# A change to a kernel

A Trainium2 kernel in Tile. Each change is traced through the code before it is run; then its result is given, and at the end why.

## The inputs

From the reference program:

~~~python
D_MODEL = 2048
BATCH = 1
SEQ = 256
DEPTH = 2
GRID_W = 64
CTX_LEN = 256
N_MIXERS = 3
HEAD_DIM = 128
N_HEADS = D_MODEL // HEAD_DIM
N_KV_HEADS = 4
GQA_GROUP = N_HEADS // N_KV_HEADS
Q_BLOCK = 128
ROPE_THETA = 10000.0
D_FF = -(-8 * D_MODEL // (3 * 256)) * 256
HYENA_EMB = 33
HYENA_ORDER = 64
HYENA_FAST_DECAY = 0.3
HYENA_SLOW_DECAY = 1.5
HYENA_TARGET = 1e-2
N_MOD = 6
NORM_EPS = 1e-6
F32 = jnp.float32
kernel_name = 'hybrid_hyena_shortconv_gqa_dit_trunk'
_drawn_inputs = setup_inputs
def setup_inputs(seed: int = 0) -> dict:
    key = jax.random.key(seed)
    n_a = len(range(0, DEPTH, N_MIXERS))
    n_b = len(range(1, DEPTH, N_MIXERS))
    n_c = len(range(2, DEPTH, N_MIXERS))
    keys = iter(jax.random.split(key, 40))
    def nrm(shape, scale):
        return jax.random.normal(next(keys), shape, F32) * scale
    d, f = D_MODEL, D_FF
    qkv_cols = (N_HEADS + 2 * N_KV_HEADS) * HEAD_DIM
    return {
        'x': nrm((BATCH, SEQ, d), 1.0),
        'c': nrm((BATCH, d), 1.0),
        'ctx': nrm((BATCH, CTX_LEN, d), 1.0),
        'c_ctx': nrm((d,), 1.0),
        'norm1_g': 1.0 + nrm((DEPTH, d), 0.02),
        'norm2_g': 1.0 + nrm((DEPTH, d), 0.02),
        'w_mod': nrm((DEPTH, d, N_MOD * d), 0.5 * d ** -0.5),
        'b_mod': nrm((DEPTH, N_MOD * d), 0.02),
        'ffn_w_gate': nrm((DEPTH, d, f), d ** -0.5),
        'ffn_w_up': nrm((DEPTH, d, f), d ** -0.5),
        'ffn_w_down': nrm((DEPTH, f, d), f ** -0.5),
        'hy_w_in': nrm((n_a, d, 3 * d), d ** -0.5),
        'hy_b_in': nrm((n_a, 3 * d), 0.02),
        'hy_short_w': nrm((n_a, 3, 3 * d), 3 ** -0.5),
        'hy_short_b': nrm((n_a, 3 * d), 0.02),
        'hy_f_w1': nrm((n_a, HYENA_EMB, HYENA_ORDER), HYENA_EMB ** -0.5),
        'hy_f_b1': nrm((n_a, HYENA_ORDER), 0.1),
        'hy_f_w2': nrm((n_a, HYENA_ORDER, HYENA_ORDER), HYENA_ORDER ** -0.5),
        'hy_f_b2': nrm((n_a, HYENA_ORDER), 0.1),
        'hy_f_w3': nrm((n_a, HYENA_ORDER, HYENA_ORDER), HYENA_ORDER ** -0.5),
        'hy_f_b3': nrm((n_a, HYENA_ORDER), 0.1),
        'hy_f_w4': nrm((n_a, HYENA_ORDER, 2 * d), 0.01),
        'hy_f_freq': 1.0 + nrm((n_a, HYENA_ORDER), 0.02),
        'hy_skip': nrm((n_a, d), 1.0),
        'hy_w_out': nrm((n_a, d, d), d ** -0.5),
        'hy_b_out': nrm((n_a, d), 0.02),
        'sc_w_in': nrm((n_b, d, 3 * d), d ** -0.5),
        'sc_conv_w': nrm((n_b, 3, d), 3 ** -0.5),
        'sc_w_out': nrm((n_b, d, d), d ** -0.5),
        'at_w_qkv': nrm((n_c, d, qkv_cols), d ** -0.5),
        'at_q_g': 1.0 + nrm((n_c, HEAD_DIM), 0.02),
        'at_k_g': 1.0 + nrm((n_c, HEAD_DIM), 0.02),
        'at_w_o': nrm((n_c, d, d), d ** -0.5),
        'final_g': 1.0 + nrm((d,), 0.02),
    }
def setup_inputs(seed=0):
    import zlib
    import numpy as np
    out = dict(_drawn_inputs(seed))
    spreads = {}
    factors = {'norm1_g': 2.882,
     'norm2_g': 6.739,
     'hy_b_in': 3.446,
     'hy_short_b': 3.93,
     'hy_f_b1': 3.921,
     'hy_f_b2': 3.534,
     'hy_f_b3': 2.883,
     'hy_f_freq': 8.0,
     'hy_b_out': 45.847,
     'final_g': 8.09}
    for name, (base, spread) in spreads.items():
        noise = np.random.default_rng([zlib.crc32(name.encode()), seed]).standard_normal(out[name].shape)
        drawn = base * np.exp(spread * noise) if base else spread * noise
        out[name] = jnp.asarray(drawn.astype(out[name].dtype))
    for name, factor in factors.items():
        out[name] = (out[name] * factor).astype(out[name].dtype)
    return out
~~~

## The kernel

This version passes the check below. Parts that the changes do not touch are left out, as marked.

~~~python
# ... lines 1 to 5 stand in the diff
from concourse import mybir
from concourse.masks import make_identity
from concourse._compat import with_exitstack
F32 = mybir.dt.float32
F32R = mybir.dt.float32r
I32 = mybir.dt.int32
AF = mybir.ActivationFunctionType
ALU = mybir.AluOpType
P = 128
D = 2048
KT = D // P
T = 256
FF = 5632
NFA, NFB = 24, 20
G = 4
EPS = 1e-6
L_EMB = 33
L_ORD = 64
# ... lines 24 to 29 stand in the diff
PI2_1 = 6.28125
PI2_2 = 0.0019350051879882812
PI2_3 = 2.0 * math.pi - PI2_1 - PI2_2
_VEC = [
    ("n1g", 2 * KT), ("n2g", 2 * KT), ("bmod", 2 * 6 * KT), ("hbin", 3 * KT),
    ("hsw", 9 * KT), ("hsb", 3 * KT), ("hbo", KT), ("scw", 3 * KT), ("fg", KT),
]
NV = sum(n for _, n in _VEC)
VOFF = {}
_o = 0
for _n, _c in _VEC:
# ... lines 41 to 58 stand in the diff
    def S(shape, dt=F32, name="s"):
        return slot.tile(shape, dt, tag="slot", name=nm(name))
    def t1(name="t1", dt=F32):
        return tmp.tile([P, T], dt, tag="t1", name=nm(name))
    def t2(name="t2", dt=F32):
        return tmp.tile([P, 512], dt, tag="t2", name=nm(name), bufs=4)
    def ps(name="ps"):
        return psp.tile([P, 512], F32, tag="ps", name=nm(name))
# ... lines 67 to 72 left out
    nc.sync.dma_start(out=zT, in_=A["k_zT"])
    fw1 = cst.tile([L_EMB, L_ORD], F32, name="fw1")
    nc.sync.dma_start(out=fw1, in_=A["hy_f_w1"][0])
    fcol = cst.tile([P, 4], F32, name="fcol")
    nc.sync.dma_start(out=fcol, in_=A["f_cols"])
    fw2 = cst.tile([L_ORD, L_ORD], F32, name="fw2")
# ... lines 79 to 97 stand in the diff
    ones = cst.tile([P, P], F32, name="ones")
# ... lines 99 to 104 stand in the diff
        nc.tensor.matmul(pc, ones[0:1, :], crow[i // 2][:, (i % 2) * 512:(i % 2 + 1) * 512], start=True, stop=True)
        nc.scalar.activation(out=cb[:, i * 512:(i + 1) * 512], in_=pc, func=AF.Silu)
    NU = 4
    upad = []
    for i in range(NU):
        u = cst.tile([P, T + 2], F32, name=f"upad{i}")
# ... lines 111 to 116 left out
    macc, mval, msc = {}, {}, {}
    for l in range(2):
        for m in range(6):
            macc[l, m] = cst.tile([P, KT, 2], F32, name=f"macc{l}_{m}")
            mval[l, m] = cst.tile([P, KT], F32, name=f"mval{l}_{m}")
# ... lines 122 to 131 left out
    for kb in range(4):
        for m in (1, 0):
            for kt in range(4 * kb, 4 * kb + 4):
                for h in range(2):
                    fin = (kt == 4 * kb + 3 and h == 1)
                    mod_list.append((0, m, kt, h, (4 * kb, 4 * kb + 4) if fin else None))
    for l, ms in ((0, (2,)), (0, (4, 3)), (0, (5,)), (1, (1, 0)), (1, (2,)), (1, (4, 3)), (1, (5,))):
        for kb in range(4):
# ... lines 140 to 143 left out
    mod_pos = [0]
    def emit_mods(n):
        for _ in range(n):
            if mod_pos[0] >= len(mod_list):
                return
            l, m, kt, h, fin = mod_list[mod_pos[0]]
            mod_pos[0] += 1
            r = rawp.tile([P, 1024], F32, tag="raw", name=nm("mraw"))
            nc.sync.dma_start(out=r, in_=A["wm"][l, m, kt, h])
            nc.vector.scalar_tensor_tensor(
                out=r, in0=r, scalar=1.0, in1=cb[:, h * 1024:(h + 1) * 1024],
                op0=ALU.mult, op1=ALU.mult, accum_out=macc[l, m][:, kt, h:h + 1])
            if fin:
                mod_finish(l, m, *fin)
    def mods_through(n):
        emit_mods(max(0, n - mod_pos[0]))
    mod_end = {(e[0], e[1], e[2] // 4): i + 1 for i, e in enumerate(mod_list)}
    def need_mods(l, m, kb=3):
        mods_through(mod_end[l, m, kb])
    def split(dst_hi, dst_lo, src):
        nc.scalar.copy(out=dst_hi, in_=src)
        nc.vector.tensor_tensor(out=dst_lo, in0=src, in1=dst_hi.bitcast(F32), op=ALU.subtract)
    stream, spos, semit, ready = [], [0], [0], {}
# ... lines 167 to 179 stand in the diff
        emit_mods(n)
    bg = []
    def flush_bg():
        while bg:
            bg.pop(0)()
    def next_chunk():
        i = spos[0]
        spos[0] += 1
        while semit[0] < min(i + LA + 1, len(stream)):
# ... lines 189 to 193 left out
    def lin(pss, rhs, k0, k1, start, stop, hooks={}, w=T):
        for kc in range(k0, k1, 2):
            hi, lo = next_chunk()
            if (kc - k0) // 2 in hooks:
                hooks[(kc - k0) // 2]()
            for kk in range(2):
                xh, xl = rhs(kc + kk)
# ... lines 201 to 235 stand in the diff
        def add(self, x4):
            sq = S([P, 4, T], F32, "sq")
            nc.scalar.activation(out=sq, in_=x4, func=AF.Square)
            h = t2("sqh").rearrange("p (a b) -> p a b", a=2)
            nc.vector.tensor_tensor(out=h, in0=sq[:, 0:2, :], in1=sq[:, 2:4, :], op=ALU.add)
            if self.t is None:
                self.t = S([P, 2, T], F32, "ssacc")
                nc.vector.tensor_copy(out=self.t, in_=h)
            else:
# ... lines 245 to 256 stand in the diff
            kt = 4 * kb + j
# ... lines 258 to 263 stand in the diff
                                           in1=hi.bitcast(F32), op0=ALU.add, op1=ALU.subtract)
    def sin_layer(w, rhs, bcol, n):
        p = ps("pf")
        nc.tensor.matmul(p[:n, :T], w, rhs, start=True, stop=True)
        y = tmp.tile([n, T], F32, tag="t1", name=nm("fy"))
        nc.vector.tensor_scalar(out=y, in0=p[:n, :T], scalar1=fcol[:n, bcol:bcol + 1], scalar2=fcol[:n, 3:4],
                                op0=ALU.add, op1=ALU.mult)
        k = tmp.tile([n, T], F32, tag="t1", name=nm("fk"))
        nc.vector.tensor_scalar(out=k, in0=y, scalar1=1.0 / (2 * math.pi), scalar2=ROUND_MAGIC, op0=ALU.mult, op1=ALU.add)
        nc.vector.tensor_scalar(out=k, in0=k, scalar1=-ROUND_MAGIC, scalar2=None, op0=ALU.add)
        for c in (PI2_1, PI2_2, PI2_3):
            nc.vector.scalar_tensor_tensor(out=y, in0=k, scalar=-c, in1=y, op0=ALU.mult, op1=ALU.add)
        nc.vector.tensor_scalar(out=y, in0=y, scalar1=3.1415925, scalar2=-3.1415925, op0=ALU.min, op1=ALU.max)
# ... lines 277 to 283 stand in the diff
    def load_filter(b):
        w4 = S([P, 512], F32, "w4")
        nc.sync.dma_start(out=w4, in_=A["w4"][b])
        sk = tmp.tile([1, 512], F32, tag="t2", name=nm("skip"), bufs=4)
        nc.sync.dma_start(out=sk, in_=A["hy_skip"][0:1, b * 512:(b + 1) * 512])
        w4t.append(w4)
        skt.append(sk)
    def sin_task(i):
        if i == 0:
            st0["h"] = sin_layer(fw1, zT, 0, L_ORD)
        elif i == 1:
            st0["h"] = sin_layer(fw2, st0["h"], 1, L_ORD)
        else:
            h = sin_layer(fw3, st0["h"], 2, P)
            nc.gpsimd.memset(h[L_ORD:P, 0:1], 0.0)
            hn = cst.tile([P, T], F32, name="hneg")
# ... lines 300 to 316 stand in the diff
        for which in range(2):
# ... lines 318 to 324 stand in the diff
    def kspec_task(b, which):
        kt = S([P, 2, 512], F32, "Kspec")
        for j in range(2):
# ... lines 328 to 334 stand in the diff
        Kb[b].append(kt)
    def load_m():
# ... lines 337 to 358 stand in the diff
        return [ps() for _ in range(G)]
    a0 = getter(*acts0)
    part = {}
    def win_chunks(g, c0, c1):
        return [A["hw_in"][g, c] for c in range(c0, c1)]
    def stage1(g):
        def run():
            pss = four_ps()
            lin(pss, a0, 0, KB1, True, True)
            pt = S([P, 4, T], F32, "part")
            for n in range(G):
                nc.scalar.activation(out=pt[:, n, :], in_=pss[n][:, 0:T], func=AF.Identity, bias=V("hbin", g * 4 + n))
            part[g] = pt
        return run
    s1_groups = []
# ... lines 374 to 385 stand in the diff
        if b_ap is None:
            nc.scalar.activation(out=c, in_=u[:, 1:T + 1], func=AF.Copy, scale=w(1))
        else:
            nc.scalar.activation(out=c, in_=u[:, 1:T + 1], func=AF.Identity, scale=w(1), bias=b_ap)
        c2 = t1("cv2")
        nc.vector.scalar_tensor_tensor(out=c2, in0=u[:, 0:T], scalar=w(0), in1=c, op0=ALU.mult, op1=ALU.add)
        nc.vector.scalar_tensor_tensor(out=out_ap, in0=u[:, 2:T + 2], scalar=w(2), in1=c2, op0=ALU.mult, op1=ALU.add)
# ... lines 393 to 404 stand in the diff
                hconv(u, o[:, n, :], g * 4 + n)
                if dst is vx:
# ... lines 407 to 416 stand in the diff
                nc.scalar.activation(out=u[:, 1:T + 1], in_=pss[n][:, 0:T], func=AF.Identity, bias=V("hbin", g * 4 + n))
                hconv(u, o[:, n, :], g * 4 + n)
            x0c[g] = o
        return run
    def seg_T(b):
        def run():
            h, l = S([P, 2, 512], F32R, "vTh"), S([P, 2, 512], F32R, "vTl")
            for t in range(2):
                pt = ps("pT")
                for n in range(G):
                    nc.tensor.transpose(out=pt[:, n * P:(n + 1) * P], in_=vx[b][:, n, t * P:(t + 1) * P], identity=ident)
                split(h[:, t, :], l[:, t, :], pt)
            vT[b] = (h, l)
        return run
    def seg_D(b):
        def run():
            h, l = vT.pop(b)
            U = []
            for f in range(4):
                pu = ps("pU")
                which, j = f // 2, f % 2
                for t in range(2):
                    c0 = which * 512 + t * 256 + j * P
                    wh, wl = m_hi[:, c0:c0 + P], m_lo[:, c0:c0 + P]
# ... lines 441 to 447 left out
            for j in range(2):
                for which in range(2):
                    a, c = t2("ym"), t2("yn")
                    k1, k2 = (Kc, Ks) if which == 0 else (Ks, Kc)
# ... lines 452 to 457 left out
    def seg_I(b):
        def run():
            yh, yl = Y.pop(b)
            z = S([P, 4, T], F32, "z")
            for n in range(G):
                pz = ps("pz")
                o = pz[:, 0:T]
                i = 0
                for which in range(2):
                    for j in range(2):
                        c0 = which * 512 + j * 256
                        mh, ml = m_hi[:, c0:c0 + 256], m_lo[:, c0:c0 + 256]
                        wh = yh[which][:, j, n * P:(n + 1) * P]
                        wl = yl[which][:, j, n * P:(n + 1) * P]
                        nc.tensor.matmul(o, wh, mh, start=(i == 0), stop=False)
                        nc.tensor.matmul(o, wh, ml, start=False, stop=False)
                        nc.tensor.matmul(o, wl, mh, start=False, stop=(i == 3))
# ... lines 475 to 499 stand in the diff
            xt = S([P, 4, T], F32, "xres")
            nc.sync.dma_start(out=xt, in_=A["xT"][:, 4 * kb:4 * kb + 4, :])
            xres.append(xt)
    def bias_xres(ng):
        need_mods(0, 2, ng)
        gb = cst.tile([P, 4], F32, tag="gb", name=nm("gb"), bufs=2)
        nc.vector.tensor_tensor(out=gb, in0=mval[0, 2][:, 4 * ng:4 * ng + 4], in1=V("hbo", 4 * ng, 4), op=ALU.mult)
        for j in range(4):
            xa = xres[ng][:, j, :]
# ... lines 509 to 515 stand in the diff
        def __init__(self, l, first, key):
            self.l, self.key = l, key
            self.sc, self.sh = (1, 0) if first else (4, 3)
# ... lines 519 to 524 stand in the diff
            need_mods(l, self.sh, (k0 + n - 1) // 4)
            f = S([P, 3, XW], F32, "xs")[:, 0:n, :]
            for j in range(n):
                kt = k0 + j
                nc.scalar.activation(out=f[:, j, 0:T], in_=xres[kt // 4][:, kt % 4, :], func=AF.Copy,
                                     scale=msc[l, self.sc][:, kt:kt + 1])
            nc.vector.tensor_copy(out=f[:, :, T:XW],
                                  in_=mval[l, self.sh][:, k0:k0 + n].unsqueeze(2).to_broadcast([P, n, XW - T]))
# ... lines 533 to 563 stand in the diff
        lin(pss, rhs, 0, k1, True, True)
        pt = S([P, 4, T], F32, "pt")
        for n in range(G):
            nc.scalar.copy(out=pt[:, n, :], in_=pss[n][:, 0:T])
        return pt, None
    def combine(o, acc, pc, n):
        pt, col = pc
        if col is None:
            nc.vector.tensor_tensor(out=o, in0=acc, in1=pt[:, n, :], op=ALU.add)
        else:
            nc.vector.scalar_tensor_tensor(out=o, in0=acc, scalar=col[:, n:n + 1], in1=pt[:, n, :],
# ... lines 575 to 580 stand in the diff
            nc.vector.scalar_tensor_tensor(out=xa, in0=pss[n][:, 0:T], scalar=mval[l, gate][:, kt:kt + 1], in1=xa,
                                           op0=ALU.mult, op1=ALU.add)
        if key is not None:
# ... lines 584 to 589 stand in the diff
            if k0 == 0:
                box[ng] = four_ps()
            lin(box[ng], rhs, k0, k1, k0 == 0, k1 == nk)
            if k1 == nk:
                need_mods(l, gate, ng)
# ... lines 595 to 607 stand in the diff
        segs.append(w0(ng, (0, 16)))
    def ffn(l, key_in, key_out, mods, mods0, nsplit):
        H, part2 = {}, {}
# ... lines 611 to 621 stand in the diff
                lin(pss, en.get, k0, KT, True, True)
                if g % 2 == 0:
                    H[g // 2] = (S([P, 4, T], F32R, "hh"), S([P, 4, T], F32R, "hl"))
                hh, hl = H[g // 2]
                c = (g % 2) * 2
                ht = t2("ht")
                v = [p[:, 0:T] for p in pss]
                if k0:
                    pc = part2.pop(g)
                    v = [combine(t1("cg"), v[n], pc, n) for n in range(G)]
                for j in range(2):
                    sg = t1("sg")
                    nc.scalar.activation(out=sg, in_=v[j], func=AF.Silu)
                    nc.vector.tensor_tensor(out=ht[:, j * T:(j + 1) * T], in0=v[2 + j], in1=sg, op=ALU.mult)
                split(hh[:, c:c + 2, :], hl[:, c:c + 2, :], ht.rearrange("p (a b) -> p a b", a=2))
# ... lines 637 to 639 left out
        f0 = 0
        for ph, nf in enumerate((NFA, NFB)):
# ... lines 642 to 645 left out
                hh, hl = H[k // 4]
                return hh[:, k % 4, :], hl[:, k % 4, :]
            for ng in range(4):
                def run(ng=ng, h=h, nf=nf, ph=ph):
                    pss = four_ps()
# ... lines 651 to 666 stand in the diff
            if kind == "gc":
                o = S([P, 4, T], F32, "gc")
                for n in range(G):
                    if k0:
                        combine(o[:, n, :], pss[n][:, 0:T], psc[0], n)
                    else:
                        nc.scalar.copy(out=o[:, n, :], in_=pss[n][:, 0:T])
                gcS[b] = o
            elif kind == "xv":
# ... lines 676 to 682 stand in the diff
                zh, zl = S([P, 4, T], F32R, "zh"), S([P, 4, T], F32R, "zl")
                z = cvS[b]
                for n in range(G):
                    nc.vector.tensor_tensor(out=z[:, n, :], in0=pss[n][:, 0:T], in1=z[:, n, :], op=ALU.mult)
# ... lines 687 to 693 stand in the diff
    def z1(k):
        zh, zl = Z1[k // 4]
# ... lines 696 to 716 stand in the diff
def _chunks(w):
    k, n = w.shape
    return np.ascontiguousarray(
        w.reshape(k // 256, 2, P, n // 512, 512).transpose(3, 0, 2, 1, 4)).reshape(n // 512, k // 256, P, 1024)
def _cols(v):
    return np.ascontiguousarray(v.reshape(-1, P).T)
def _shape_constants():
# ... lines 724 to 735 left out
    dcol = np.exp(-t.astype(np.float64) * step * 512.0 * np.arange(4)[None, :]).astype(f32)
# ... lines 737 to 740 left out
    kd = np.concatenate([pack(np.cos(np.outer(lag, th))), pack(np.sin(np.outer(lag, th)))], axis=1)
# ... lines 742 to 752 left out
    I = {k: np.asarray(v) for k, v in inputs.items()}
# ... lines 754 to 780 left out
    A = {k: nc.dram_tensor(f"in_{k}", v.shape, mybir.dt.from_np(v.dtype), kind="ExternalInput").ap()
         for k, v in arr.items()}
# ... lines 783 to 788 left out
~~~

## The check

Each version is built for the chip and then run in the instruction-level simulator with its race detector on. The run must end, and the outputs must be finite and agree with the reference within bounds. A version can fail by a data race, a semaphore race, a deadlock, NaN or inf, wrong values, a read of memory that it has not written, or a refusal by the build. The simulator fills memory that was never written with NaN and refuses most reads of bytes that still belong to an earlier tile. Tile gives a tile its slot at its first write; tiles of one tag take their slots in the order in which the code first writes them, while other ready work may be reordered; a deadlock over slots is found when the kernel is built.

## Change 1, to the kernel above

~~~diff
--- before.py
+++ after.py
@@ -1,5 +1,5 @@
 import math
-from contextlib import ExitStack
+from contextlib import ExitStack, nullcontext
 import numpy as np
 import concourse.bass as bass
 import concourse.tile as tile
@@ -24,6 +24,15 @@
 KB1 = 8
 KD = 8
 NSPLIT = 10
+HM = 0.6
+HMO = 0.8
+PREP = 2
+MF0, MA, ML1 = 0.57, 0.9, 0.66
+HP = 0
+HS, HR = 2, 1
+HT, HD, HI = 1, 1, 4
+NAT = 0
+NATZ = 0
 XW = T + 2
 RSQRT_MAGIC = float(0x5F3759DF)
 ROUND_MAGIC = 12582912.0
@@ -41,18 +50,20 @@
     VOFF[_n] = _o
     _o += _c
 class Seg:
-    def __init__(self, fn, chunks=(), mods=0.0):
-        self.fn, self.chunks, self.mods = fn, list(chunks), mods
+    def __init__(self, fn, chunks=(), mods=0.0, native=0):
+        self.fn, self.chunks, self.mods, self.native = fn, list(chunks), mods, native
 @with_exitstack
 def trunk_kernel(ctx: ExitStack, tc: tile.TileContext, A, out):
     nc = tc.nc
     cst = ctx.enter_context(tc.tile_pool(name="cst", bufs=1))
-    rawp = ctx.enter_context(tc.tile_pool(name="rawp", bufs=5))
+    rawp = ctx.enter_context(tc.tile_pool(name="rawp", bufs=7))
     hilo = ctx.enter_context(tc.tile_pool(name="hilo", bufs=3))
-    slot = ctx.enter_context(tc.tile_pool(name="slot", bufs=31))
+    slot = ctx.enter_context(tc.tile_pool(name="slot", bufs=29))
     tmp = ctx.enter_context(tc.tile_pool(name="tmp", bufs=6))
     psp = ctx.enter_context(tc.tile_pool(name="psp", bufs=8, space=bass.MemoryType.PSUM))
     uid = [0]
+    def urgent(n):
+        return tc.high_priority(n) if n else nullcontext()
     def nm(s):
         uid[0] += 1
         return f"{s}_{uid[0]}"
@@ -79,19 +90,10 @@
     nc.sync.dma_start(out=fw2, in_=A["hy_f_w2"][0])
     fw3 = cst.tile([L_ORD, P], F32, name="fw3")
     nc.sync.dma_start(out=fw3, in_=A["f_w3x2"])
-    x0 = []
-    for kb in range(4):
-        xt = S([P, 4, T], F32, "xin")
-        nc.sync.dma_start(out=xt, in_=A["xT"][:, 4 * kb:4 * kb + 4, :])
-        x0.append(xt)
     vec = cst.tile([P, NV], F32, name="vec")
     nc.sync.dma_start(out=vec, in_=A["vecs"])
     dcol = cst.tile([P, 2, 4], F32, name="dcol")
     nc.sync.dma_start(out=dcol, in_=A["k_dcol"])
-    kd = S([P, 1024], F32, "kd")
-    nc.sync.dma_start(out=kd, in_=A["k_kd"])
-    dec = S([P, 2, 512], F32, "dec")
-    nc.sync.dma_start(out=dec, in_=A["k_decay"])
     def V(name, i=0, n=1):
         o = VOFF[name] + i
         return vec[:, o:o + n]
@@ -99,6 +101,8 @@
     nc.vector.memset(ones, 1.0)
     ident = cst.tile([P, P], F32, name="ident")
     make_identity(nc, ident)
+    epsc = cst.tile([P, 1], F32, name="epsc")
+    nc.vector.memset(epsc, EPS)
     cb = cst.tile([P, D], F32, name="cb")
     for i in range(4):
         pc = ps("pc")
@@ -167,13 +171,16 @@
     LA = 2
     credit = [0.0]
     def emit_chunk(i):
-        ap, mods = stream[i]
+        ap, mods, native = stream[i]
         r = rawp.tile([P, 1024], F32, tag="raw", name=nm("wraw"))
         nc.sync.dma_start(out=r, in_=ap)
-        hi = hilo.tile([P, 1024], F32R, tag="hi", name=nm("whi"))
-        lo = hilo.tile([P, 1024], F32R, tag="lo", name=nm("wlo"))
-        split(hi, lo, r)
-        ready[i] = (hi, lo)
+        if native:
+            ready[i] = (r, None)
+        else:
+            hi = hilo.tile([P, 1024], F32R, tag="hi", name=nm("whi"))
+            lo = hilo.tile([P, 1024], F32R, tag="lo", name=nm("wlo"))
+            split(hi, lo, r)
+            ready[i] = (hi, lo)
         credit[0] += mods
         n = int(credit[0])
         credit[0] -= n
@@ -201,35 +208,49 @@
                 for n in range(G):
                     o = pss[n][:, 0:w]
                     c0 = kk * 512 + n * P
-                    wh, wl = hi[:, c0:c0 + P], lo[:, c0:c0 + P]
                     st = start and kc == k0 and kk == 0
                     sp = stop and kc + 2 >= k1 and kk == 1
+                    if lo is None:
+                        nc.tensor.matmul(o, hi[:, c0:c0 + P], xh, start=st, stop=sp)
+                        continue
+                    wh, wl = hi[:, c0:c0 + P], lo[:, c0:c0 + P]
                     nc.tensor.matmul(o, wh, xh, start=st, stop=False)
                     nc.tensor.matmul(o, wh, xl, start=False, stop=False)
                     nc.tensor.matmul(o, wl, xh, start=False, stop=sp)
+    def rsqrt_steps(v, y, a, b):
+        nc.vector.tensor_scalar(out=y.bitcast(I32), in0=v.bitcast(I32), scalar1=-0.5, scalar2=RSQRT_MAGIC, op0=ALU.mult, op1=ALU.add)
+        for _ in range(3):
+            nc.vector.tensor_tensor(out=a, in0=y, in1=y, op=ALU.mult)
+            nc.vector.scalar_tensor_tensor(out=b, in0=a, scalar=-0.5, in1=v, op0=ALU.mult, op1=ALU.mult)
+            nc.vector.scalar_tensor_tensor(out=y, in0=b, scalar=1.5, in1=y, op0=ALU.add, op1=ALU.mult)
     def rstd_from(parts):
         p = ps("pss")
         for h in range(2):
             cols = [t[:, j, h * P:(h + 1) * P] for t in parts for j in range(t.shape[1])]
             for i, c in enumerate(cols):
                 nc.tensor.matmul(p[:, h:h + 1], c, ones[:, 0:1], start=(i == 0), stop=(i == len(cols) - 1))
-        rs = cst.tile([P, 6, 2], F32, tag="rs", name=nm("rs"), bufs=2)
+        rs = cst.tile([P, 4, 2], F32, tag="rs", name=nm("rs"), bufs=2)
         v, y, a, b = rs[:, 0, :], rs[:, 1, :], rs[:, 2, :], rs[:, 3, :]
-        nc.vector.tensor_scalar(out=v, in0=p[:, 0:2], scalar1=1.0 / D, scalar2=EPS, op0=ALU.mult, op1=ALU.add)
-        nc.vector.tensor_scalar(out=a.bitcast(I32), in0=v.bitcast(I32), scalar1=1, scalar2=None, op0=ALU.logical_shift_right)
-        nc.vector.tensor_scalar(out=y.bitcast(I32), in0=a.bitcast(I32), scalar1=-1.0, scalar2=RSQRT_MAGIC, op0=ALU.mult, op1=ALU.add)
+        nc.scalar.activation(out=v, in_=p[:, 0:2], func=AF.Identity, scale=1.0 / D, bias=epsc)
+        g = nc.gpsimd
+        g.tensor_scalar(out=y.bitcast(I32), in0=v.bitcast(I32), scalar1=-0.5, scalar2=RSQRT_MAGIC, op0=ALU.mult, op1=ALU.add)
         for _ in range(3):
-            nc.vector.tensor_tensor(out=a, in0=y, in1=y, op=ALU.mult)
-            nc.vector.scalar_tensor_tensor(out=b, in0=a, scalar=-0.5, in1=v, op0=ALU.mult, op1=ALU.mult)
-            nc.vector.scalar_tensor_tensor(out=y, in0=b, scalar=1.5, in1=y, op0=ALU.add, op1=ALU.mult)
+            g.tensor_tensor(out=a, in0=y, in1=y, op=ALU.mult)
+            g.tensor_tensor(out=b, in0=a, in1=v, op=ALU.mult)
+            g.tensor_scalar(out=a, in0=b, scalar1=-0.5, scalar2=1.5, op0=ALU.mult, op1=ALU.add)
+            g.tensor_tensor(out=y, in0=y, in1=a, op=ALU.mult)
         d = t1("rdiag")
         for h in range(2):
-            nc.vector.tensor_scalar(out=d[:, h * P:(h + 1) * P], in0=ident, scalar1=y[:, h:h + 1], scalar2=None, op0=ALU.mult)
-        q = ps("pr")
-        nc.tensor.matmul(q[:, 0:T], ones, d, start=True, stop=True)
-        r = cst.tile([P, T], F32, tag="rstd", name=nm("rstd"), bufs=1)
-        nc.scalar.copy(out=r, in_=q[:, 0:T])
-        return r
+            nc.scalar.activation(out=d[:, h * P:(h + 1) * P], in_=ident, func=AF.Copy, scale=y[:, h:h + 1])
+        def fin(raw=False):
+            q = ps("pr")
+            nc.tensor.matmul(q[:, 0:T], ones, d, start=True, stop=True)
+            if raw:
+                return q[:, 0:T]
+            r = cst.tile([P, T], F32, tag="rstd", name=nm("rstd"), bufs=1)
+            nc.scalar.copy(out=r, in_=q[:, 0:T])
+            return r
+        return fin
     class Acc:
         def __init__(self):
             self.t = None
@@ -245,12 +266,17 @@
                 nc.vector.tensor_tensor(out=self.t, in0=self.t, in1=h, op=ALU.add)
         def rstd(self):
             return rstd_from([self.t])
-    def act_tiles():
-        hs = [S([P, 4, T], F32R, "ah") for _ in range(4)]
-        ls = [S([P, 4, T], F32R, "al") for _ in range(4)]
-        return hs, ls
-    def getter(hs, ls):
-        return lambda k: (hs[k // 4][:, k % 4, :], ls[k // 4][:, k % 4, :])
+    def act_tiles(nat=0):
+        n = (KT - nat + 3) // 4
+        hs = [S([P, 4, T], F32R, "ah") for _ in range(n)]
+        ls = [S([P, 4, T], F32R, "al") for _ in range(n)]
+        full = {}
+        if nat:
+            t = S([P, 4, T], F32, "af")
+            full = {KT - nat + i: t[:, i, :] for i in range(nat)}
+        return hs, ls, full
+    def getter(hs, ls, full):
+        return lambda k: (full[k], None) if k in full else (hs[k // 4][:, k % 4, :], ls[k // 4][:, k % 4, :])
     def make_a(acts, kb, xt, rstd, l, first):
         sc, sh = (1, 0) if first else (4, 3)
         for j in range(4):
@@ -258,6 +284,9 @@
             u = t1("an")
             nc.vector.scalar_tensor_tensor(out=u, in0=xt[:, j, :], scalar=msc[l, sc][:, kt:kt + 1], in1=rstd,
                                            op0=ALU.mult, op1=ALU.mult)
+            if kt in acts[2]:
+                nc.scalar.activation(out=acts[2][kt], in_=u, func=AF.Identity, bias=mval[l, sh][:, kt:kt + 1])
+                continue
             hi = acts[0][kb][:, j, :]
             nc.scalar.activation(out=hi, in_=u, func=AF.Identity, bias=mval[l, sh][:, kt:kt + 1])
             nc.vector.scalar_tensor_tensor(out=acts[1][kb][:, j, :], in0=u, scalar=mval[l, sh][:, kt:kt + 1],
@@ -277,7 +306,7 @@
         h = cst.tile([n, T], F32, tag=f"fh{n}", name=nm("fh"), bufs=1)
         nc.scalar.activation(out=h, in_=y, func=AF.Sin)
         return h
-    acts0 = act_tiles()
+    acts0 = act_tiles(NAT)
     m_hi, m_lo = S([P, 1024], F32R, "mh"), S([P, 1024], F32R, "ml")
     Kb, w4t, skt = [], [], []
     st0 = {}
@@ -300,17 +329,30 @@
             nc.scalar.copy(out=hn[0:L_ORD, :], in_=h[0:L_ORD, :])
             nc.scalar.activation(out=hn[L_ORD:P, :], in_=h[L_ORD:P, :], func=AF.Copy, scale=-1.0)
             st0["hs"] = (h, hn)
-    def sq_task():
-        sq0 = []
-        for kb in range(4):
-            sq = S([P, 4, T], F32, "sq0")
-            nc.scalar.activation(out=sq, in_=x0[kb], func=AF.Square)
-            sq0.append(sq)
-            if kb:
-                nc.vector.tensor_tensor(out=sq0[0], in0=sq0[0], in1=sq, op=ALU.add)
-        st0["sq"] = sq0[0]
+    x0 = []
+    def load_x(kb):
+        xt = S([P, 4, T], F32, "xin")
+        nc.sync.dma_start(out=xt, in_=A["xT"][:, 4 * kb:4 * kb + 4, :])
+        x0.append(xt)
+    def sq_task(kb):
+        if kb == 0:
+            st0["pss"] = ps("pss0")
+        sq = S([P, 4, T], F32, "sq0")
+        nc.scalar.activation(out=sq, in_=x0[kb], func=AF.Square)
+        for j in range(4):
+            nc.tensor.matmul(st0["pss"][:, 0:T], ones, sq[:, j, :], start=(kb == 0 and j == 0), stop=(kb == 3 and j == 3))
     def rstd_task():
-        st0["r"] = rstd_from([st0["sq"]])
+        v = S([P, T], F32, "rv")
+        y = cst.tile([P, T], F32, tag="rstd", name=nm("rstd"), bufs=1)
+        nc.vector.tensor_scalar(out=v, in0=st0["pss"][:, 0:T], scalar1=1.0 / D, scalar2=EPS, op0=ALU.mult, op1=ALU.add)
+        rsqrt_steps(v, y, S([P, T], F32, "ra"), S([P, T], F32, "rb"))
+        st0["r"] = y
+    kdt = {}
+    def load_k():
+        kdt["kd"] = S([P, 1024], F32, "kd")
+        nc.sync.dma_start(out=kdt["kd"], in_=A["k_kd"])
+        kdt["dec"] = S([P, 2, 512], F32, "dec")
+        nc.sync.dma_start(out=kdt["dec"], in_=A["k_decay"])
     def kfil_task(b, t):
         if t == 0:
             st0["k"] = [S([P, 2, 512], F32, "kfil") for _ in range(2)]
@@ -318,7 +360,7 @@
             p = ps("pkf")
             nc.tensor.matmul(p, st0["hs"][which][:, t * P:(t + 1) * P], w4t[b], start=True, stop=True)
             c = st0["k"][which][:, t, :]
-            nc.vector.scalar_tensor_tensor(out=c, in0=p, scalar=dcol[:, t, b:b + 1], in1=dec[:, t, :],
+            nc.vector.scalar_tensor_tensor(out=c, in0=p, scalar=dcol[:, t, b:b + 1], in1=kdt["dec"][:, t, :],
                                            op0=ALU.mult, op1=ALU.mult)
             if which == 0 and t == 0:
                 nc.gpsimd.tensor_tensor(out=c[0:1, :], in0=c[0:1, :], in1=skt[b], op=ALU.add)
@@ -328,7 +370,7 @@
             pk = ps("pk")
             for t in range(2):
                 c0 = which * 512 + t * 256 + j * P
-                nc.tensor.matmul(pk, kd[:, c0:c0 + P], st0["k"][which][:, t, :], start=(t == 0), stop=(t == 1))
+                nc.tensor.matmul(pk, kdt["kd"][:, c0:c0 + P], st0["k"][which][:, t, :], start=(t == 0), stop=(t == 1))
             nc.scalar.activation(out=kt[:, j, :], in_=pk, func=AF.Copy, scale=1.0 / T)
         if which == 0:
             Kb.append([])
@@ -337,22 +379,24 @@
         r = rawp.tile([P, 1024], F32, tag="raw", name=nm("draw"))
         nc.sync.dma_start(out=r, in_=A["k_m"])
         split(m_hi, m_lo, r)
-    tasks = [lambda: sin_task(0), sq_task, lambda: sin_task(1), lambda: sin_task(2), rstd_task]
-    for b in range(4):
-        tasks += [lambda b=b: kfil_task(b, 0), lambda b=b: kfil_task(b, 1),
-                  lambda b=b: kspec_task(b, 0), lambda b=b: kspec_task(b, 1)]
-    for i, t in enumerate(tasks):
-        t()
-        if i < 4:
-            load_filter(i)
-        mods_through(2 * i)
-        if mod_pos[0] >= 16 and "a0" not in st0 and "r" in st0:
-            st0["a0"] = True
-            make_a(acts0, 0, x0[0], st0["r"], 0, True)
+    def a_task(kb):
+        make_a(acts0, kb, x0[kb], st0["r"], 0, True)
+    def seq(*steps):
+        for s in steps:
+            if isinstance(s, int):
+                emit_mods(s)
+            else:
+                s[0](*s[1:])
+    seq((load_x, 0), 2, (sin_task, 0), (load_x, 1), 1, (sin_task, 1), (load_x, 2), (load_filter, 0), 1,
+        (sin_task, 2), (load_k,), (load_x, 3), 1, (sq_task, 0), 1, (kfil_task, 0, 0), (sq_task, 1), 1, (kfil_task, 0, 1),
+        (sq_task, 2), (load_filter, 1), 1, (kspec_task, 0, 0), 1, (kspec_task, 0, 1), (sq_task, 3), 1,
+        (kfil_task, 1, 0), 2, (kfil_task, 1, 1), (load_filter, 2), 1, (rstd_task,), (kspec_task, 1, 0), 2, (kspec_task, 1, 1), 2,
+        (kfil_task, 2, 0), 2, (kfil_task, 2, 1), (load_filter, 3), 1, (kspec_task, 2, 0), 2, (kspec_task, 2, 1), 2,
+        (kfil_task, 3, 0), (a_task, 0), 1, (kfil_task, 3, 1), 2, (kspec_task, 3, 0), 2, (kspec_task, 3, 1))
+    mods_through(32)
     rstd0 = st0["r"]
-    mods_through(32)
     for kb in range(1, KB1 // 4):
-        make_a(acts0, kb, x0[kb], rstd0, 0, True)
+        a_task(kb)
     segs = []
     X = {}
     def four_ps():
@@ -374,12 +418,12 @@
     for b in range(4):
         s1_groups += [4 + b, 8 + b]
     for g in s1_groups:
-        segs.append(Seg(stage1(g), win_chunks(g, 0, KB1 // 2), mods=1.0))
-    def finish_acts():
-        mods_through(64)
-        for kb in range(KB1 // 4, 4):
-            make_a(acts0, kb, x0[kb], rstd0, 0, True)
-    segs.insert(len(segs) - 1, Seg(finish_acts))
+        segs.append(Seg(stage1(g), win_chunks(g, 0, KB1 // 2), mods=8.0 / len(s1_groups)))
+    def late_act(kb):
+        need_mods(0, 0, kb)
+        a_task(kb)
+    segs.insert(len(segs) - len(s1_groups) // 2 + 1, Seg(lambda: bg.append(lambda: late_act(2))))
+    segs.append(Seg(lambda: late_act(3)))
     segs.append(Seg(load_m))
     def conv(u, out_ap, w, b_ap):
         c = t1("cv")
@@ -393,12 +437,12 @@
     def hconv(u, out_ap, tix):
         conv(u, out_ap, lambda j: V("hsw", j * 48 + tix), V("hsb", tix))
     x1c, x0c, vx, vT, Y, Z0 = {}, {}, {}, {}, {}, {}
-    def stage2_part(g, dst):
+    def stage2_part(g, dst, hooks={}):
         def run():
             pss = four_ps()
-            lin(pss, a0, KB1, KT, True, True)
+            lin(pss, a0, KB1, KT, True, True, hooks)
             pt = part.pop(g)
-            o = S([P, 4, T], F32, "x1c") if dst is x1c else S([P, 4, T], F32, "vx")
+            o = S([P, 4, T], F32, "x1c")
             for n in range(G):
                 u = next_upad()
                 nc.vector.tensor_tensor(out=u[:, 1:T + 1], in0=pss[n][:, 0:T], in1=pt[:, n, :], op=ALU.add)
@@ -407,10 +451,10 @@
                     nc.vector.tensor_tensor(out=o[:, n, :], in0=o[:, n, :], in1=x1c[g - 8][:, n, :], op=ALU.mult)
             dst[g % 4] = o
         return run
-    def stage2_x0(g):
+    def stage2_x0(g, hooks={}):
         def run():
             pss = four_ps()
-            lin(pss, a0, 0, KT, True, True)
+            lin(pss, a0, 0, KT, True, True, hooks)
             o = S([P, 4, T], F32, "x0c")
             for n in range(G):
                 u = next_upad()
@@ -475,25 +519,20 @@
                         i += 1
                 nc.vector.tensor_tensor(out=z[:, n, :], in0=o, in1=x0c[b][:, n, :], op=ALU.mult)
             zh, zl = S([P, 4, T], F32R, "zh"), S([P, 4, T], F32R, "zl")
-            split(zh, zl, z)
-            Z0[b] = (zh, zl)
+            m = G - (NATZ if b == 3 else 0)
+            if m:
+                split(zh[:, 0:m, :], zl[:, 0:m, :], z[:, 0:m, :])
+            Z0[b] = (zh, zl, z)
         return run
-    HM = 0.67
     for b in range(4):
-        def sx1(b=b):
-            return Seg(stage2_part(4 + b, x1c), win_chunks(4 + b, KB1 // 2, KT // 2), mods=HM)
-        def sv(b=b):
-            return Seg(stage2_part(8 + b, vx), win_chunks(8 + b, KB1 // 2, KT // 2), mods=HM)
-        def sx0(b=b):
-            return Seg(stage2_x0(b), win_chunks(b, 0, KT // 2), mods=HM)
-        segs.append(sx1())
-        if b > 0:
-            segs.append(Seg(seg_D(b - 1)))
-        segs.append(sv())
-        if b > 0:
-            segs.append(Seg(seg_I(b - 1)))
-        segs.append(sx0())
-        segs.append(Seg(seg_T(b)))
+        hx1 = {HT: seg_T(b - 1)} if b else {}
+        hv = {HD: seg_D(b - 1)} if b else {}
+        hx0 = {HI: seg_I(b - 1)} if b else {}
+        if b == 3:
+            hx0[1], hx0[6] = seg_T(3), seg_D(3)
+        segs.append(Seg(stage2_part(4 + b, x1c, hx1), win_chunks(4 + b, KB1 // 2, KT // 2), mods=HM))
+        segs.append(Seg(stage2_part(8 + b, vx, hv), win_chunks(8 + b, KB1 // 2, KT // 2), mods=HM))
+        segs.append(Seg(stage2_x0(b, hx0), win_chunks(b, 0, KT // 2), mods=HM))
     xres = []
     def load_xres():
         for kb in range(4):
@@ -509,7 +548,9 @@
             nc.scalar.activation(out=xa, in_=xa, func=AF.Identity, bias=gb[:, j:j + 1])
     segs.append(Seg(load_xres))
     def z0(k):
-        zh, zl = Z0[k // 4]
+        zh, zl, z = Z0[k // 4]
+        if k >= KT - NATZ:
+            return z[:, k % 4, :], None
         return zh[:, k % 4, :], zl[:, k % 4, :]
     acc_box, entries = {}, {}
     class Entry:
@@ -519,6 +560,7 @@
             self.first = first
             self.h, self.lo = {}, {}
             self.done = 0
+            self.ev = []
             entries[key] = self
         def prep(self, i):
             l, k0, n = self.l, 3 * i, min(3, KD - 3 * i)
@@ -533,31 +575,47 @@
             self.h[i], self.lo[i] = S([P, 3, XW], F32R, "xsh")[:, 0:n, :], S([P, 3, XW], F32R, "xsl")[:, 0:n, :]
             split(self.h[i], self.lo[i], f)
         def after(self, ng):
-            while 3 * self.done < KD and (min(3 * self.done + 3, KD) - 1) // 4 <= ng:
+            while 3 * self.done < KD and PREP <= ng:
                 bg.append(lambda i=self.done: self.prep(i))
                 self.done += 1
         def rhs(self, k):
             return self.h[k // 3][:, k % 3, :], self.lo[k // 3][:, k % 3, :]
         def stats(self):
-            self.r = acc_box[self.key].rstd()
+            with urgent(HP):
+                self.fin = acc_box[self.key].rstd()
+        def stats2(self):
+            with urgent(HP):
+                self.r = self.fin()
             self.acts = act_tiles()
-        def act(self, kb):
+        def act(self, kb, hp=0):
             need_mods(self.l, self.sh, kb)
-            make_a(self.acts, kb, xres[kb], self.r, self.l, self.first)
+            with urgent(hp):
+                make_a(self.acts, kb, xres[kb], self.r, self.l, self.first)
         def get(self, k):
             return getter(*self.acts)(k)
-        def group0(self, order):
+        def group(self, i, order):
             flush_bg()
             pss = four_ps()
-            hooks = {1: self.stats, 2: lambda: self.act(order[0]), 3: lambda: self.act(order[1])}
+            if i == 0:
+                hooks = {HS: self.stats}
+            else:
+                hooks = {HR: self.stats2}
+                for j, kb in enumerate(order[:3 - HR]):
+                    hooks[HR + 1 + j] = lambda kb=kb: self.act(kb)
             lin(pss, self.rhs, 0, KD, True, True, hooks, XW)
-            for kb in order[2:]:
-                bg.append(lambda kb=kb: self.act(kb))
+            if i == 1:
+                for kb in order[3 - HR:]:
+                    bg.append(lambda kb=kb: self.act(kb))
             pt = S([P, 4, T], F32, "pt")
-            col = cst.tile([P, 4], F32, tag="gcol", name=nm("gcol"), bufs=2)
-            for n in range(G):
-                nc.vector.tensor_tensor(out=pt[:, n, :], in0=pss[n][:, 0:T], in1=self.r, op=ALU.mult)
-                nc.scalar.copy(out=col[:, n:n + 1], in_=pss[n][:, T:T + 1])
+            col = cst.tile([P, 4], F32, tag="gcol", name=nm("gcol"), bufs=3)
+            def evict():
+                for n in range(G):
+                    nc.vector.tensor_tensor(out=pt[:, n, :], in0=pss[n][:, 0:T], in1=self.r, op=ALU.mult)
+                    nc.scalar.copy(out=col[:, n:n + 1], in_=pss[n][:, T:T + 1])
+            self.ev.append(evict)
+            if i == 1:
+                for e in self.ev:
+                    e()
             return pt, col
     def plain_part(rhs, k1):
         pss = four_ps()
@@ -575,6 +633,9 @@
                                            op0=ALU.add, op1=ALU.add)
         return o
     def resid(pss, ng, l, gate, key):
+        with urgent(HP if ng == 3 and key is not None else 0):
+            resid_now(pss, ng, l, gate, key)
+    def resid_now(pss, ng, l, gate, key):
         for n in range(G):
             kt = ng * 4 + n
             xa = xres[kt // 4][:, kt % 4, :]
@@ -584,6 +645,8 @@
             acc_box.setdefault(key, Acc()).add(xres[ng])
         if key in entries:
             entries[key].after(ng)
+        if key == "fin" and ng < 3:
+            bg.append(lambda: final_scale(ng))
     def wout_seg(name, ng, ks, rhs, l, gate, key, nk, box, mods):
         k0, k1 = ks
         def run():
@@ -595,13 +658,12 @@
                 if key == "n2_0":
                     bias_xres(ng)
                 resid(box.pop(ng), ng, l, gate, key)
-        return Seg(run, [A[name][ng, c] for c in range(k0 // 2, k1 // 2)], mods)
+        return Seg(run, [A[name][ng, c] for c in range(k0 // 2, k1 // 2)], mods,
+                   NATZ // 2 if name == "hw_out" and k1 == nk else 0)
     box0 = {}
     def w0(ng, ks):
-        return wout_seg("hw_out", ng, ks, z0, 0, 2, "n2_0", KT, box0, HM)
-    segs.append(w0(0, (0, 8)))
-    segs.append(Seg(seg_D(3)))
-    segs.append(w0(0, (8, 12)))
+        return wout_seg("hw_out", ng, ks, z0, 0, 2, "n2_0", KT, box0, HMO)
+    segs.append(w0(0, (0, 12)))
     segs.append(Seg(seg_I(3)))
     segs.append(w0(0, (12, 16)))
     for ng in range(1, 4):
@@ -611,11 +673,11 @@
         en = Entry(l, False, key_in)
         def gu_part(g):
             def run():
-                part2[g] = en.group0((0, 1) if nsplit > 1 else (2, 3, 0, 1)) if g == 0 else plain_part(en.get, KD)
-            return Seg(run, [A["wgu"][l, g, c] for c in range(KD // 2)], mods0 if g else 0.0)
+                part2[g] = en.group(g, (0, 1) if nsplit > 2 else (2, 3, 0, 1)) if g < 2 else plain_part(en.get, KD)
+            return Seg(run, [A["wgu"][l, g, c] for c in range(KD // 2)], mods0 if g > 1 else 0.0)
         def gu(g, k0):
             def run():
-                if nsplit > 1 and g == 0:
+                if nsplit > 2 and g == 0:
                     en.act(2)
                     en.act(3)
                 pss = four_ps()
@@ -651,16 +713,20 @@
                     lin(pss, h, 0, nf, True, True)
                     need_mods(l, 5, ng)
                     resid(pss, ng, l, 5, key_out if ph == 1 else None)
-                segs.append(Seg(run, [A["wd"][l, ng, c] for c in range(f0 // 2, (f0 + nf) // 2)], mods))
+                segs.append(Seg(run, [A["wd"][l, ng, c] for c in range(f0 // 2, (f0 + nf) // 2)],
+                                mods if ng < 3 or ph == 0 else 0.0))
             f0 += nf
-    ffn(0, "n2_0", "n1_1", 0.5, 0.9, NSPLIT)
+    ffn(0, "n2_0", "n1_1", MF0, MA, NSPLIT)
     e1 = Entry(1, True, "n1_1")
     gcS, cvS, Z1, psc = {}, {}, {}, {}
-    def sc_part():
-        psc[0] = e1.group0((2, 3, 0, 1))
-    segs.append(Seg(sc_part, [A["sw_in"][4, c] for c in range(KD // 2)], 0.0))
+    def sc_part(i):
+        def run():
+            psc[i] = e1.group(i, (2, 3, 0, 1))
+        return Seg(run, [A["sw_in"][(4, 8)[i], c] for c in range(KD // 2)], 0.0)
+    segs.append(sc_part(0))
+    segs.append(sc_part(1))
     def sc_seg(kind, b):
-        k0 = KD if (kind == "gc" and b == 0) else 0
+        k0 = KD if kind != "gb" and b == 0 else 0
         def run():
             pss = four_ps()
             lin(pss, e1.get, k0, KT, True, True)
@@ -676,7 +742,10 @@
                 o = S([P, 4, T], F32, "cvS")
                 for n in range(G):
                     u = next_upad()
-                    nc.vector.tensor_tensor(out=u[:, 1:T + 1], in0=pss[n][:, 0:T], in1=gcS[b][:, n, :], op=ALU.mult)
+                    v = pss[n][:, 0:T]
+                    if k0:
+                        v = combine(t1("cx"), v, psc[1], n)
+                    nc.vector.tensor_tensor(out=u[:, 1:T + 1], in0=v, in1=gcS[b][:, n, :], op=ALU.mult)
                     conv(u, o[:, n, :], lambda j, n=n: V("scw", j * KT + b * 4 + n), None)
                 cvS[b] = o
             else:
@@ -687,7 +756,7 @@
                 split(zh, zl, z)
                 Z1[b] = (zh, zl)
         g = {"gb": 0, "gc": 4, "xv": 8}[kind] + b
-        return Seg(run, [A["sw_in"][g, c] for c in range(k0 // 2, KT // 2)], 0.57)
+        return Seg(run, [A["sw_in"][g, c] for c in range(k0 // 2, KT // 2)], ML1)
     for b in range(4):
         for kind in ("gc", "xv", "gb"):
             segs.append(sc_seg(kind, b))
@@ -696,21 +765,25 @@
         return zh[:, k % 4, :], zl[:, k % 4, :]
     box1 = {}
     for ng in range(4):
-        segs.append(wout_seg("sw_out", ng, (0, 16), z1, 1, 2, "n2_1", KT, box1, 0.57))
-    ffn(1, "n2_1", "fin", 0.2, 0.0, 1)
+        segs.append(wout_seg("sw_out", ng, (0, 16), z1, 1, 2, "n2_1", KT, box1, ML1 if ng < 3 else 0.0))
+    ffn(1, "n2_1", "fin", 0.2, 0.0, 2)
+    def final_scale(kb):
+        for j in range(4):
+            xa = xres[kb][:, j, :]
+            nc.scalar.activation(out=xa, in_=xa, func=AF.Copy, scale=V("fg", kb * 4 + j))
     def final():
-        r = acc_box["fin"].rstd()
+        final_scale(3)
+        r = acc_box["fin"].rstd()(raw=True)
         for kb in range(4):
-            o = S([P, 4, T], F32, "fo")
-            for j in range(4):
-                kt = kb * 4 + j
-                nc.vector.scalar_tensor_tensor(out=o[:, j, :], in0=xres[kb][:, j, :], scalar=V("fg", kt), in1=r,
-                                               op0=ALU.mult, op1=ALU.mult)
-            nc.sync.dma_start(out=out[:, 4 * kb:4 * kb + 4, :], in_=o)
+            for c in range(2):
+                o = S([P, 2, T], F32, "fo")
+                nc.vector.tensor_tensor(out=o, in0=xres[kb][:, 2 * c:2 * c + 2, :],
+                                        in1=r.unsqueeze(1).to_broadcast([P, 2, T]), op=ALU.mult)
+                nc.sync.dma_start(out=out[:, 4 * kb + 2 * c:4 * kb + 2 * c + 2, :], in_=o)
     segs.append(Seg(final))
     for s in segs:
-        for ap in s.chunks:
-            stream.append((ap, s.mods))
+        for i, ap in enumerate(s.chunks):
+            stream.append((ap, s.mods, i >= len(s.chunks) - s.native))
     for s in segs:
         s.fn()
     assert spos[0] == len(stream) and mod_pos[0] == len(mod_list), (spos, len(stream), mod_pos, len(mod_list))
~~~

### Trace

1. Hunks in order.
- Imports and constants: `nullcontext`, HM, HMO, PREP, HS=2, HR=1, HP=0, HT/HD/HI, NAT=NATZ=0. `Seg` gets `native`.
- Pools: `rawp` 5→7, `slot` 31→29, `psp` stays 8 banks of tag "ps". `urgent` is added.
- Loads: xin, kd and dec move into tasks. `epsc` is new.
- `emit_chunk` and `lin` get a native branch (`lo is None`).
- `rstd_from`: GpSimd Newton steps, a ScalarE diagonal, and a returned closure `fin`, which takes one "ps" tile.
- `act_tiles`, `getter`, `make_a`: native tiles.
- Prologue: `sq_task` accumulates through TensorE into `pss0`; `rstd_task` and `seq` are new.
- Hyena: `late_act`; seg_T, seg_D and seg_I become hooks inside `lin`.
- `Entry`: `stats` and `stats2` split, `group0` becomes `group(i)` with deferred `evict`.
- `resid`, `wout_seg`, `ffn`, `sc_part`, `sc_seg`, `final_scale`, `final`: callers adjusted.

2. Space. `rawp` grows by two tiles of 1024 × 4 = 4096 bytes, +8192. `slot` holds [P,4,T] fp32, 4 × 256 × 4 = 4096 bytes, and loses two, −8192. `epsc` and one more `gcol` buffer add small tiles, and `rs` shrinks. The net growth is small.

3. Is the native path reachable with a None operand? NAT=0 gives n=(16−0+3)//4=4 in `act_tiles` and an empty `full`; `kt in acts[2]` is false. NATZ=0 gives native 0, so `i >= len(s.chunks) - 0` is never true. `m = G`, so the whole z is split, and `k >= 16` never holds for k to 15. The branch is dead in every trip.

4. Are the new operands legal? `g.tensor_scalar` and `g.tensor_tensor` touch only views of `rs`, an SBUF tile; v comes from `nc.scalar.activation(out=v, in_=p[:, 0:2], ...)`, so ScalarE makes the PSUM read. The Trainium skill's PSUM page bars GpSimd from PSUM, and no such operand appears. `epsc` is memset before use. The seed, -0.5 times the bits plus the magic, is fp32 arithmetic rounded by a few hundred units, which three Newton steps absorb. Each GpSimd step computes y·(1.5−0.5·y²·v), the same formula as before.

5. Prologue order. `seq` runs load_x 0, sin 0, load_x 1, sin 1, load_x 2, sin 2, load_k, load_x 3, then sq 0. `kdt["dec"]` is written in `load_k` before `kfil_task(0,0)`, and `load_filter` 0 to 3 each precede their kfil_task. `st0["hs"]` is set in sin_task 2. `rstd_task` follows sq 3, and a_task 0 follows it. Is `msc` for block 0 ready at a_task 0? The emitted mods before it are 2+1+1+1+1+1+1+1+1+1+1+2+1+2+2+2+1+2+2 = 26, and block 0 of m=1 and m=0 is 16 entries. It is complete.

6. PSUM in the prologue: `pss0` holds one bank from sq 0 to rstd_task, while kfil and kspec take transient banks that are evicted by VectorE or ScalarE. Eight banks suffice there.

7. Hyena hooks. For b=1, `seg_T(0)` at hook 1 reads vx[0], written by the earlier stage2_part(8). `seg_D(0)` at hook 1 of the v segment pops vT[0]. `seg_I(0)` at hook 4 of the x0 segment reads x0c[0] and Y[0]. For b=3, hook 1 is seg_T(3), hook 4 seg_I(2), hook 6 seg_D(3), within hook indices 0 to 7 of that 8-chunk lin. `seg_I(3)` runs after `w0(0,(0,12))`, with x0c[3] set, and before k=12..15 reads Z0[3]. Banks in seg_D: four of the running lin plus four `pU` is exactly 8, and the `pU` tiles are consumed by the following elementwise work, which does not depend on the lin. That fits.

8. Entry groups: does bank use still fit when eviction is deferred? `group(0, ...)` takes `pss = four_ps()`; chunk 0 of `lin` writes all four, so four banks are owned. Hook HS=2 runs `stats`, which writes one more "ps" tile `p`, read by the activation into v; that bank is free again soon after. The group ends with
`self.ev.append(evict)`
and, for i=0, no call of `evict`. So the four accumulators of group 0 remain unread and own four banks.

9. `group(1, ...)`: `flush_bg()`, then `four_ps()` again. `lin` at kc=0 (index 0) has no hook, as the hooks are {1: stats2, 2: act, 3: act}. Its matmuls write n=0..3, so four more banks are owned. Total 4 + 4 = 8, all of `psp` (bufs=8, one tag, a 2 KiB bank each).

10. At kc=2, index 1 equals HR, and the hook runs before that chunk's matmuls: `self.r = self.fin()`. Inside, `q = ps("pr")` and `nc.tensor.matmul(q[:, 0:T], ones, d, ...)` first-write a ninth tile of tag "ps". Which of the eight could be released first? Group 0's four are read only by `evict`, whose first line is `nc.vector.tensor_tensor(out=pt[:, n, :], in0=pss[n][:, 0:T], in1=self.r, op=ALU.mult)`. `self.r` is `r`, written by `nc.scalar.copy(out=r, in_=q[:, 0:T])`, which needs q. Group 1's four are accumulated further by kc=2..6 and are then read by the same `evict` with the same `self.r`.

11. Could reordering break the circle? The tag's tiles are first written in code order: group 0's four, `p`, group 1's four, q. q cannot go ahead of group 1's four, and even then group 1's fourth tile would have to precede `evict`. Data also fix it: evict ← r ← q ← a bank ← evict. `evict` needs the multiplication by r for tiles of both groups. `urgent(HP)` with HP=0 is a nullcontext, so no priority alters it.

12. Did the earlier form have this circle? `group0` had only its own four tiles, with `stats` taking one and `pr` one more, at most 6, and evicted straight after its lin. The second group without eviction is what brings the count to 9.

13. Is it met on every path? `ffn(0, "n2_0", ...)` calls `en.group(g, ...)` for g=0 and g=1 unconditionally (nsplit=10), and `sc_part(0)`, `sc_part(1)` and the second ffn repeat it.

14. Remaining places. `final` uses `r` raw in PSUM as the single PSUM input of a VectorE op beside SBUF xres, which is legal. `final_scale(ng)` is queued after `Acc.add` has read xres, so the statistics use unscaled values. `sc_seg` for xv, b=0 starts at KD and combines with psc[1], matching `sw_in[8]`.

15. Weighing. No illegal operand or missing writer was found ahead of the entry. The slot circle of steps 8 to 11 is certain on any schedule and falls to slot allocation while the kernel is built, before any value is computed. The forecast is a deadlock over PSUM slots at the first Entry.

Verdict before the run: it deadlocks (chance of passing: 4 in 100).

### Result

The version deadlocked.

~~~text
DeadlockException: Deadlock detected!
Tile pr_1016_6040 (needed by I-6041, InstMatmult from kernel.py::247) is waiting for a slot of tag 'ps' of pool 'psp' (bufs=8); all of that tag's slots are held by ps_1006_6000, ps_1007_6001, ps_1008_6002, ps_1009_6003, ps_985_5851, ps_986_5852, ps_987_5853, ps_988_5854.
Tile whi_1052_6228 (needed by I-6230, InstTensorCopy from kernel.py::168) is waiting for a slot of tag 'hi' of pool 'hilo' (bufs=3); all of that tag's slots are held by whi_1027_6078, whi_1034_6124, whi_1048_6195.
Tile mraw_1083_6442 (needed by I-6443, InstDMACopy from kernel.py::156) is waiting for a slot of tag 'raw' of pool 'rawp' (bufs=7); all of that tag's slots are held by wraw_1051_6226, wraw_1055_6259, wraw_1059_6295, wraw_1068_6337, wraw_1072_6370, wraw_1076_6403, wraw_1080_6436.
If the tiles on a line above must be live at the same time, raise bufs= for their tag or give some of them another tag.
  line 857, in kernel: with tile.TileContext(nc) as tc:
~~~

## Trying a fix

Steps 8 to 11 found this: ps_985 to ps_988 are group 0's banks, ps_1006 to ps_1009 group 1's, and pr_1016 is q. The hi and raw lines follow from it. HR = 1 set it off; q must precede group 1's first matmul.

~~~diff
--- before.py
+++ after.py
@@ -30,5 +30,5 @@
 MF0, MA, ML1 = 0.57, 0.9, 0.66
 HP = 0
-HS, HR = 2, 1
+HS, HR = 2, 0
 HT, HD, HI = 1, 1, 4
 NAT = 0
~~~

With HR = 0, `lin` runs `stats2` before group 1's first matmul, so q takes a fifth bank and the copy into `r` frees it; both groups then hold eight until `evict`. The acts move one hook earlier, and the order (2, 3, 0, 1) runs three of them in hooks, which lengthens the life of their slots a little against 29. A later deadlock or a numeric fault, hidden so far, remains the main risk. Chance of passing: 80 in 100.

The patched version passed the check.

The run confirms that with `stats2` ahead of group 1's matmuls the build completes and the outputs agree; the patched version was not run on a chip. The fault is cured. "q must precede group 1's first matmul" is too strict: q need only precede the group's fourth tile. What is given up is chunk 0 of group 1 ahead of q. Calling `stats2` at hook 3 of group 0 is another place, untested.

## Why change 1 failed

The deciding rule is that a tile gets its slot at its first write, tiles of one tag are first written in code order, and a slot stays held until its readers are done. It comes from the stated build rules and the message. Before the change, `group0` called its own `stats` with only its four accumulators live and evicted them at its end, so the matmul that makes `r` always found a bank.

On a chip. The build stops while the instructions are being ordered, so no program exists and nothing reaches a chip.

The trace in hindsight. The right cause was reached: steps 8 to 11 decided it, and the patched version's pass bears it out.

Three steps contain a false statement. Step 1 calls `rstd_task` new, but the kernel before the change already had it and only its body was replaced. Step 5 says the mods before `(a_task, 0)` "= 26"; its sum has two 1s too many. The integers printed are 2, eight 1s, then 2, 1, 2, 2, 2, 1, 2, 2, which make 24. That still exceeds the 16 entries of block 0, so its conclusion stands. Step 11 says that even with `q` ahead of group 1's fourth tile the circle would hold, and that data also fix it; but the `evict` of group 0 reads no tile of group 1, so with `q` written earlier a bank would be left for it and group 0 could then be evicted. What closes the circle is the order of first writes within the tag, which step 11 also gives, so its conclusion stands. The patched version changes that order, and the acts move with it.

Step 7's claim that the `pU` tiles are consumed without the lin rested partly on left-out lines of `seg_D`; the patched version's pass is consistent with it.

To carry over. When the last read of some tiles waits for a value that itself needs a tile of the same tag, as with these PSUM accumulators, count every tile of the tag live at that tile's first write against `bufs`, and check whether any holder can be released without it.
